# A change to a kernel

A Trainium2 kernel in Tile. Each change is traced through the code before it is run; then its result is given, and at the end why.

## The inputs

From the reference program:

~~~python
D_MODEL = 1024
BATCH = 1
SEQ = 4096
DEPTH = 1
CHUNK = 64
EPS = 1e-6
D_MIX = D_MODEL
A_WIDTH = D_MIX // 4
A_HEADS = 4
A_HEAD_DIM = A_WIDTH // A_HEADS
SGU_BLOCK = 128
B_WIDTH = D_MIX // 4
POOL_WINDOWS = (2, 4, 8, 16)
B_GROUPS = len(POOL_WINDOWS)
B_GROUP_DIM = B_WIDTH // B_GROUPS
C_WIDTH = D_MIX - A_WIDTH - B_WIDTH
C_HEADS = 8
C_HEAD_DIM = C_WIDTH // C_HEADS
CONV_WIDTH = 4
LRU_C = 8.0
SPLIT_SIZES = (A_WIDTH, A_WIDTH, A_WIDTH, B_WIDTH, B_WIDTH, C_WIDTH, C_WIDTH)
D_IN = sum(SPLIT_SIZES)
SPLIT_POINTS = tuple(int(v) for v in np.cumsum(SPLIT_SIZES)[:-1])
kernel_name = 'hybrid_sgu_pool_rglru_parallel_heads'
_drawn_inputs = setup_inputs
def setup_inputs(seed: int = 0) -> dict:
    key = jax.random.key(seed)
    ks = jax.random.split(key, 20)
    f32 = jnp.float32
    x = jax.random.normal(ks[0], (BATCH, SEQ, D_MODEL), f32)
    norm_g = 1.0 + 0.1 * jax.random.normal(ks[1], (DEPTH, D_MODEL), f32)
    w_in = jax.random.normal(ks[2], (DEPTH, D_MODEL, D_IN), f32) * D_MODEL ** -0.5
    sgu_norm_g = 1.0 + 0.1 * jax.random.normal(ks[3], (DEPTH, A_WIDTH), f32)
    sgu_w = jax.random.normal(ks[4], (DEPTH, A_HEADS, SGU_BLOCK, SGU_BLOCK), f32) * SGU_BLOCK ** -0.5
    sgu_b = 1.0 + 0.1 * jax.random.normal(ks[5], (DEPTH, A_HEADS, SGU_BLOCK), f32)
    pool_w = jax.random.normal(ks[6], (DEPTH, B_GROUPS, B_GROUP_DIM, B_GROUP_DIM), f32) * B_GROUP_DIM ** -0.5
    pool_b = 0.02 * jax.random.normal(ks[7], (DEPTH, B_WIDTH), f32)
    pool_scale = 1.0 + 0.1 * jax.random.normal(ks[8], (DEPTH, B_WIDTH), f32)
    conv_w = jax.random.normal(ks[9], (DEPTH, CONV_WIDTH, C_WIDTH), f32) * CONV_WIDTH ** -0.5
    conv_b = 0.02 * jax.random.normal(ks[10], (DEPTH, C_WIDTH), f32)
    lru_wa = jax.random.normal(ks[11], (DEPTH, C_HEADS, C_HEAD_DIM, C_HEAD_DIM), f32) * C_HEAD_DIM ** -0.5
    lru_ba = 0.02 * jax.random.normal(ks[12], (DEPTH, C_WIDTH), f32)
    lru_wx = jax.random.normal(ks[13], (DEPTH, C_HEADS, C_HEAD_DIM, C_HEAD_DIM), f32) * C_HEAD_DIM ** -0.5
    lru_bx = 0.02 * jax.random.normal(ks[14], (DEPTH, C_WIDTH), f32)
    u = jax.random.uniform(ks[15], (DEPTH, C_WIDTH), f32, 0.9, 0.999)
    a0 = u ** (1.0 / LRU_C)
    lru_lambda = jnp.log(a0) - jnp.log1p(-a0)
    branch_norm_g = 1.0 + 0.1 * jax.random.normal(ks[16], (DEPTH, D_MIX), f32)
    w_out = jax.random.normal(ks[17], (DEPTH, D_MIX, D_MODEL), f32) * D_MIX ** -0.5
    final_g = 1.0 + 0.1 * jax.random.normal(ks[18], (D_MODEL,), f32)
    return {'x': x, 'norm_g': norm_g, 'w_in': w_in, 'sgu_norm_g': sgu_norm_g, 'sgu_w': sgu_w,
            'sgu_b': sgu_b, 'pool_w': pool_w, 'pool_b': pool_b, 'pool_scale': pool_scale,
            'conv_w': conv_w, 'conv_b': conv_b, 'lru_wa': lru_wa, 'lru_ba': lru_ba,
            'lru_wx': lru_wx, 'lru_bx': lru_bx, 'lru_lambda': lru_lambda,
            'branch_norm_g': branch_norm_g, 'w_out': w_out, 'final_g': final_g}
def setup_inputs(seed=0):
    import zlib
    import numpy as np
    out = dict(_drawn_inputs(seed))
    spreads = {}
    factors = {'sgu_norm_g': 12.946, 'sgu_b': 10.163, 'pool_b': 7.492, 'lru_ba': 29.703, 'lru_bx': 26.156}
    for name, (base, spread) in spreads.items():
        noise = np.random.default_rng([zlib.crc32(name.encode()), seed]).standard_normal(out[name].shape)
        drawn = base * np.exp(spread * noise) if base else spread * noise
        out[name] = __import__('jax').numpy.asarray(drawn.astype(out[name].dtype))
    for name, factor in factors.items():
        out[name] = (out[name] * factor).astype(out[name].dtype)
    return out
~~~

## The kernel

This version passes the check below. Lines that stand in the diff are not repeated here, as marked.

~~~python
import math
from contextlib import ExitStack
import concourse.bass as bass
import concourse.tile as tile
from concourse import mybir
from concourse.bass_isa import ReduceOp
from concourse._compat import with_exitstack
from concourse.masks import make_identity
F16 = mybir.dt.float16
F32 = mybir.dt.float32
F32R = mybir.dt.float32r
I32 = mybir.dt.int32
AF = mybir.ActivationFunctionType
ALU = mybir.AluOpType
AX = mybir.AxisListType
P = 128
D = 1024
S = 4096
T = 512
NCH = S // T
KT = D // P
NB = T // P
EPS = 1e-6
WINDOWS = (2, 4, 8, 16)
# ... lines 25 to 31 stand in the diff
    nc = tc.nc
    V, A, G, PE = nc.vector, nc.scalar, nc.gpsimd, nc.tensor
    PSUM = bass.MemoryType.PSUM
    cst = ctx.enter_context(tc.tile_pool(name="cst", bufs=1))
    wts = ctx.enter_context(tc.tile_pool(name="wts", bufs=1))
    big = ctx.enter_context(tc.tile_pool(name="big", bufs=2))
    hp = ctx.enter_context(tc.tile_pool(name="hp", bufs=8))
    yp = ctx.enter_context(tc.tile_pool(name="yp", bufs=1))
    zp = ctx.enter_context(tc.tile_pool(name="zp", bufs=8))
    tmp = ctx.enter_context(tc.tile_pool(name="tmp", bufs=2))
    sml = ctx.enter_context(tc.tile_pool(name="sml", bufs=2))
    acc = ctx.enter_context(tc.tile_pool(name="acc", bufs=4, space=PSUM))
    aux = ctx.enter_context(tc.tile_pool(name="aux", bufs=4, space=PSUM))
    drm = ctx.enter_context(tc.tile_pool(name="drm", bufs=4, space=bass.MemoryType.DRAM))
    prm = cst.tile([P, NPAR], F32, name="prm")
# ... lines 47 to 54 stand in the diff
    def allmax(dst, src):
        G.partition_all_reduce(dst, src, P, ReduceOp.max)
    def col(name, n=1):
        return cst.tile([P, n], F32, name=name)
    def scr(name, n=1):
        return sml.tile([P, n], F32, name=name, bufs=2 if n < 3 else 1)
    m = scr("wm")
    V.tensor_reduce(out=m, in_=pc(NG, 8), axis=AX.X, op=ALU.max, apply_absolute_value=True)
    ma = scr("wma")
    allmax(ma, m)
    V.tensor_scalar_max(ma, ma, 1e-30)
    eg = col("eg")
    exponent(eg, ma)
    ieg = scr("ws")
# ... lines 69 to 80 stand in the diff
            for b in range(2 * NB):
                xt = zp.tile([P, T], F32, name="hz")
                nc.sync.dma_start(out=xt, in_=x[b // 2 * P:(b // 2 + 1) * P, b % 2 * T:(b % 2 + 1) * T])
                A.activation(out=xt, in_=xt, func=AF.Square, accum_out=ssq[:, b:b + 1])
            s2 = ssq.rearrange("p (b c) -> p b c", c=2)
            V.tensor_tensor(out=s2[:, :, 0], in0=s2[:, :, 0], in1=s2[:, :, 1], op=ALU.add)
            ssq = s2[:, :, 0]
        else:
            for b in range(NB):
                xt = big.tile([P, D], F32, name="big")
                nc.sync.dma_start(out=xt, in_=x[n * T + b * P:n * T + (b + 1) * P, :])
                A.activation(out=xt, in_=xt, func=AF.Square, accum_out=ssq[:, b:b + 1])
            ssq = ssq[:, 0:NB]
        rs = sml.tile([P, NB], F32, name="xrs")
        V.tensor_scalar(out=rs, in0=ssq, scalar1=1.0 / D, scalar2=EPS, op0=ALU.mult, op1=ALU.add)
        G.tensor_tensor(out=rs, in0=rs, in1=mhalf[:, 0:NB], op=ALU.pow)
        if n == 0:
            ident = work([P, P], "ext")
            make_identity(nc, ident)
            rb = work([P, NB, P], "ti")
            R = aux.tile([P, T], F32, name="aux")
            for b in range(NB):
                V.tensor_scalar(out=rb[:, b, :], in0=onf, scalar1=rs[:, b:b + 1], scalar2=None, op0=ALU.mult)
                PE.matmul(R[:, b * P:(b + 1) * P], rb[:, b, :], ident, start=True, stop=True)
            return R
        rd = drm.tile([T], F32, name="rxd")
        nc.sync.dma_start(out=rd.rearrange("(b p) -> p b", p=P), in_=rs)
        R = tmp.tile([P, T], F32, name="Rx", bufs=1)
        nc.sync.dma_start(out=R, in_=rd.partition_broadcast(P))
        return R
    def prep_h(n, R):
        hs = []
        h0 = wts.tile([P, 2, KT, T], F16, name="h0", tag="woh") if n == 0 else None
        for k in range(KT):
            tag = ("t", "a", "tr", "ti")[k % 4] if n == 0 else "t"
            xt = work([P, T], tag)
            nc.sync.dma_start(out=xt, in_=xT[k * P:(k + 1) * P, n * T:(n + 1) * T])
            if n == 0:
                hh, hl = h0[:, 0, k, :], h0[:, 1, k, :]
            else:
                hh = hp.tile([P, T], F16, name="hh")
                hl = hp.tile([P, T], F16, name="hl")
            V.scalar_tensor_tensor(out=xt, in0=xt, scalar=gp[:, k:k + 1], in1=R, op0=ALU.mult, op1=ALU.mult)
            A.copy(out=hh, in_=xt)
            (V if k % 2 else G).tensor_tensor(out=hl, in0=xt, in1=hh, op=ALU.subtract)
            hs.append((hh, hl))
        return hs
    wgh, wgl, ev, ev2 = [], [], col("ev", 9), col("ev2", 9)
    def load_group(g):
        c0 = GROUPS[g]
        m2 = scr("wm", 2)
        st = yp.tile([P, KT, 256], F32, name=f"st{g}", tag="yh" if g % 2 else "yl")
        for hf in range(2):
            t = st[:, 4 * hf:4 * hf + 4, :]
            nc.sync.dma_start(out=t, in_=w_in[hf * 512:(hf + 1) * 512, c0:c0 + 256].rearrange("(k p) c -> p k c", p=P))
            V.tensor_reduce(out=m2[:, hf:hf + 1], in_=t, axis=AX.XY, op=ALU.max, apply_absolute_value=True)
        V.tensor_tensor(out=m2[:, 0:1], in0=m2[:, 0:1], in1=m2[:, 1:2], op=ALU.max)
        ma = scr("wma")
        allmax(ma, m2[:, 0:1])
        V.tensor_scalar_max(ma, ma, 1e-30)
        e = scr("we")
        exponent(e, ma)
        s = scr("ws")
        V.reciprocal(out=s, in_=e)
        V.tensor_scalar_mul(s, s, 2.0 ** 13)
        V.tensor_scalar(out=ev[:, g:g + 1], in0=e, scalar1=eg, scalar2=2.0 ** -22, op0=ALU.mult, op1=ALU.mult)
        V.tensor_scalar_mul(ev2[:, g:g + 1], ev[:, g:g + 1], 0.5)
        hi = wts.tile([P, KT, 256], F16, name=f"wh{g}")
        lo = wts.tile([P, KT, 256], F16, name=f"wl{g}")
        for hf in range(2):
            sl = slice(hf * 4, hf * 4 + 4)
            A.mul(out=st[:, sl, :], in_=st[:, sl, :], mul=s)
            A.copy(out=hi[:, sl, :], in_=st[:, sl, :])
            G.tensor_tensor(out=lo[:, sl, :], in0=st[:, sl, :], in1=hi[:, sl, :], op=ALU.subtract)
        wgh.append(hi)
        wgl.append(lo)
    def evc(c):
        g = GI[c]
        return ev[:, g:g + 1]
    load_group(0)
# ... lines 161 to 187 stand in the diff
        sl = slice(2 * q, 2 * q + 2)
        w8 = cvw[:, 8 * q:8 * q + 8]
        V.tensor_scalar(out=w8, in0=pc(CW + 8 * q, 8), scalar1=evc(CX0 + 256 * q), scalar2=2.0 ** 20, op0=ALU.mult, op1=ALU.mult)
        mc = scr("we", 2)
        V.tensor_reduce(out=mc, in_=w8.rearrange("p (j k) -> p j k", k=4), axis=AX.X, op=ALU.add, apply_absolute_value=True)
        ab = scr("ab", 2)
        V.scalar_tensor_tensor(out=ab, in0=pc(CB + 2 * q, 2), scalar=-1.0, in1=pc(CB + 2 * q, 2), op0=ALU.mult, op1=ALU.max)
        V.scalar_tensor_tensor(out=mc, in0=mc, scalar=2.0 ** 14, in1=ab, op0=ALU.mult, op1=ALU.add)
        mc1 = scr("wm")
        V.tensor_reduce(out=mc1, in_=mc, axis=AX.X, op=ALU.max)
        mc2 = scr("wma")
        allmax(mc2, mc1)
        V.tensor_scalar_max(mc2, mc2, 1e-30)
        ic = isc[:, q:q + 1]
        exponent(ic, mc2)
        V.tensor_scalar_mul(ic, ic, 2.0 ** -14)
        sc = scr("ws")
        V.reciprocal(out=sc, in_=ic)
        V.tensor_scalar(out=w8, in0=w8, scalar1=sc, scalar2=None, op0=ALU.mult)
        V.tensor_scalar(out=cvb[:, sl], in0=pc(CB + 2 * q, 2), scalar1=sc, scalar2=None, op0=ALU.mult)
        V.tensor_scalar(out=gsc[:, q:q + 1], in0=ge, scalar1=ic, scalar2=2.0 ** -14, op0=ALU.mult, op1=ALU.mult)
    spt = work([P, 36], "a")
    nl = spt[:, 0:4]
    V.tensor_scalar_mul(nl, pc(LAM, 4), -1.0)
    na = spt[:, 4:8]
    V.tensor_tensor(out=na, in0=nl, in1=pc(LAM, 4), op=ALU.min)
    eb = spt[:, 8:12]
    V.memset(eb, math.e)
    ex = spt[:, 12:16]
    G.tensor_tensor(out=ex, in0=eb, in1=na, op=ALU.pow)
    den = spt[:, 16:20]
    V.tensor_scalar_add(den, ex, 2.0)
    V.reciprocal(out=den, in_=den)
    ss = spt[:, 20:24]
    V.tensor_tensor(out=ss, in0=ex, in1=den, op=ALU.mult)
    s2_ = spt[:, 24:28]
    V.tensor_tensor(out=s2_, in0=ss, in1=ss, op=ALU.mult)
    at = spt[:, 28:32]
    V.memset(at, 1.0 / 17)
    for k in range(15, 0, -2):
        V.tensor_tensor(out=at, in0=at, in1=s2_, op=ALU.mult)
        V.tensor_scalar_add(at, at, 1.0 / k)
    V.tensor_tensor(out=at, in0=at, in1=ss, op=ALU.mult)
    V.tensor_scalar_max(nl, nl, 0.0)
    sp = spt[:, 32:36]
    V.scalar_tensor_tensor(out=sp, in0=at, scalar=2.0, in1=nl, op0=ALU.mult, op1=ALU.add)
    sp2 = col("sp2", 4)
    V.tensor_scalar_mul(sp2, sp, 2.0)
    spm4 = col("spm4", 4)
    V.tensor_scalar_mul(spm4, sp, -4.0)
    swT = cst.tile([P, 4, P], F32, name="swT")
    nc.sync.dma_start(out=swT, in_=sgu_wT)
    G.memset(swT[64:128, :, 0:64], 0.0)
    sbT = cst.tile([P, 2, P], F32, name="sbT")
    for h in range(4):
# ... lines 243 to 268 stand in the diff
    def pool_scale():
        V.tensor_scalar(out=pk, in0=pc(PS, 2), scalar1=evc(BX0), scalar2=pe, op0=ALU.mult, op1=ALU.mult)
        V.tensor_scalar_mul(pk, pk, 2.0 ** 7)
    om = col("om", 8)
    eo, os_ = col("eo", 8), col("os", 8)
    wout = {}
    def out_extent(k):
        t = big.tile([P, D], F32, name="big")
        nc.sync.dma_start(out=t, in_=w_out[k * P:(k + 1) * P, :])
        V.tensor_reduce(out=om[:, k:k + 1], in_=t, axis=AX.X, op=ALU.max, apply_absolute_value=True)
    def load_out(k):
        if k == 0:
            wout["h"] = wts.tile([P, KT, D], F16, name="woh", tag="woh")
            wout["l"] = wts.tile([P, KT, D], F16, name="wol", tag="wol")
        t = big.tile([P, D], F32, name="big")
        nc.sync.dma_start(out=t, in_=w_out[k * P:(k + 1) * P, :])
        A.mul(out=t, in_=t, mul=os_[:, k:k + 1])
        A.copy(out=wout["h"][:, k, :], in_=t)
        G.tensor_tensor(out=wout["l"][:, k, :], in0=t, in1=wout["h"][:, k, :], op=ALU.subtract)
    so, yc = col("so"), col("yc", 8)
    def y_scales():
        V.scalar_tensor_tensor(out=eo, in0=pc(BG, 8), scalar=-1.0, in1=pc(BG, 8), op0=ALU.mult, op1=ALU.max)
        V.tensor_tensor(out=om, in0=om, in1=eo, op=ALU.mult)
        allmax(os_, om)
        V.tensor_scalar_max(os_, os_, 1e-30)
        exponent(eo, os_)
        V.reciprocal(out=os_, in_=eo)
        V.scalar_tensor_tensor(out=os_, in0=os_, scalar=2.0 ** 13, in1=pc(BG, 8), op0=ALU.mult, op1=ALU.mult)
        evm = scr("wm")
        V.tensor_tensor(out=evm, in0=evc(CZ0), in1=evc(CZ0 + 256), op=ALU.max)
        V.tensor_tensor(out=evm, in0=evm, in1=evc(BZ0), op=ALU.max)
        V.tensor_tensor(out=evm, in0=evm, in1=evc(AZ0), op=ALU.max)
        ievm = scr("wma")
        V.reciprocal(out=ievm, in_=evm)
        eom = scr("ws")
        V.tensor_reduce(out=eom, in_=eo, axis=AX.X, op=ALU.max)
        ieom = scr("we")
        V.reciprocal(out=ieom, in_=eom)
        V.tensor_scalar(out=so, in0=eom, scalar1=evm, scalar2=2.0 ** 10, op0=ALU.mult, op1=ALU.mult)
        V.tensor_scalar(out=yc, in0=eo, scalar1=ieom, scalar2=ievm, op0=ALU.mult, op1=ALU.mult)
        for k in range(KT):
            zc = AZ0 if k < 2 else BZ0 if k < 4 else CZ0 + 256 * ((k - 4) // 2)
            V.tensor_scalar(out=yc[:, k:k + 1], in0=yc[:, k:k + 1], scalar1=evc(zc), scalar2=2.0 ** -24, op0=ALU.mult, op1=ALU.mult)
        for q in range(2):
            V.tensor_scalar(out=yc[:, 4 + 2 * q:6 + 2 * q], in0=yc[:, 4 + 2 * q:6 + 2 * q], scalar1=isc[:, q:q + 1], scalar2=None, op0=ALU.mult)
    fg = cst.tile([P, D], F32, name="fg")
    nc.sync.dma_start(out=fg, in_=final_g.partition_broadcast(P))
    chist = cst.tile([P, 4, 3], F32, name="chist")
    V.memset(chist, 0.0)
    bhist = cst.tile([P, 2, 15], F32, name="bhist")
    V.memset(bhist, 0.0)
    hlast = cst.tile([P, 4], F32, name="hlast")
    V.memset(hlast, 0.0)
    def project(hs, c):
        g, o = GI[c // 256 * 256], c % 256
        p_ = acc.tile([P, T], F32, name="acc")
        i = 0
        for k in range(KT):
            hh, hl = hs[k]
            for w, h in ((wgh, hh), (wgh, hl), (wgl, hh)):
# ... lines 329 to 372 stand in the diff
        p_ = project(hs, c)
        g = GI[c // 256 * 256]
        th = work([P, T], "th")
        A.activation(out=th, in_=p_, func=AF.Tanh, scale=ev2[:, g:g + 1])
# ... lines 377 to 386 stand in the diff
        V.tensor_copy(out=ext[:, 0:3], in_=chist[:, j, :])
        A.mul(out=ext[:, 3:T + 3], in_=p_, mul=2.0 ** -20)
        V.tensor_copy(out=chist[:, j, :], in_=ext[:, T:T + 3])
        cv = work([P, T], "cv")
# ... lines 391 to 404 stand in the diff
        A.activation(out=i_, in_=pi, func=AF.Tanh, scale=gq, bias=hb[:, 4 + j:5 + j])
        A.activation(out=a_, in_=r_, func=AF.Exp, scale=spm4[:, j:j + 1], bias=spm4[:, j:j + 1])
        A.activation(out=r_, in_=r_, func=AF.Tanh, scale=sp2[:, j:j + 1], bias=sp2[:, j:j + 1])
        V.scalar_tensor_tensor(out=i_, in0=i_, scalar=1.0, in1=cv, op0=ALU.add, op1=ALU.mult)
# ... lines 409 to 422 stand in the diff
            hcs.append(h)
        return hcs
    H = 15
    def b_window(n, hs, j):
        p_ = project(hs, BX0 + P * j)
        bx = work([P, T + 16], "ext")
        V.tensor_copy(out=bx[:, 0:H], in_=bhist[:, j, :])
        A.mul(out=bx[:, H:T + H], in_=p_, mul=2.0 ** -20)
        V.tensor_copy(out=bhist[:, j, :], in_=bx[:, T:T + H])
        s = bx
        steps = (1, 2) if j == 0 else (1, 2, 4, 8)
        off = 0
        for q, d in enumerate(steps):
            off += d
            nw = work([P, T + 16], "a")
            if q == len(steps) - 1:
                V.scalar_tensor_tensor(out=nw[:, H:T + H], in0=s[:, H - d:T + H - d], scalar=pc(WM), in1=s[:, H:T + H], op0=ALU.mult, op1=ALU.add)
            else:
                V.tensor_tensor(out=nw[:, off:T + H], in0=s[:, off - d:T + H - d], in1=s[:, off:T + H], op=ALU.add)
            s = nw
        if n == 0:
            head = sml.tile([P, 16], F32, name="head", bufs=1)
            V.tensor_tensor(out=head, in0=s[:, H:H + 16], in1=pc(ICNT + 16 * j, 16), op=ALU.mult)
            V.tensor_tensor(out=head, in0=head, in1=bx[:, H:H + 16], op=ALU.subtract)
        pf = bx[:, H:T + H]
        V.scalar_tensor_tensor(out=pf, in0=s[:, H:T + H], scalar=pc(INVW + j), in1=pf, op0=ALU.mult, op1=ALU.subtract)
        if n == 0:
            V.tensor_copy(out=pf[:, 0:16], in_=head)
# ... lines 451 to 457 stand in the diff
    def a_values(hs, b2):
        g = GI[V0]
        ssq = sml.tile([P, 2], F32, name="vssq")
        p_ = acc.tile([P, 2, 256], F32, name="acc")
        vn = zp.tile([P, 2, 256], F32, name="hz")
        for b1 in range(2):
            b = 2 * b2 + b1
            i = 0
            for k in range(KT):
                hh, hl = hs[k]
                for h, w in ((hh, wgh), (hl, wgh), (hh, wgl)):
                    PE.matmul(p_[:, b1, :], h[:, b * P:(b + 1) * P], w[g][:, k, :], start=(i == 0), stop=(i == 3 * KT - 1))
                    i += 1
            A.activation(out=vn[:, b1, :], in_=p_[:, b1, :], func=AF.Square, scale=evc(V0), accum_out=ssq[:, b1:b1 + 1])
        V.tensor_scalar(out=ssq, in0=ssq, scalar1=1.0 / 256, scalar2=EPS, op0=ALU.mult, op1=ALU.add)
        G.tensor_tensor(out=ssq, in0=ssq, in1=mhalf[:, 0:2], op=ALU.pow)
        V.tensor_scalar(out=ssq, in0=ssq, scalar1=evc(V0), scalar2=None, op0=ALU.mult)
        for b1 in range(2):
            V.scalar_tensor_tensor(out=vn[:, b1, :], in0=p_[:, b1, :], scalar=ssq[:, b1:b1 + 1], in1=sgr, op0=ALU.mult, op1=ALU.mult)
        return vn
    def a_mix(vn, j):
        ps_ = aux.tile([P, NB, P], F32, name="aux")
        for b in range(NB):
            for q in range(2):
                h = 2 * j + q
                PE.matmul(ps_[64 * q:64 * q + 64, b, :], vn[b // 2][:, b % 2, 64 * h:64 * h + 64], swT[:, h, :], start=True, stop=True)
        y = zp.tile([P, T], F32, name="hz")
        V.tensor_tensor(out=y.rearrange("p (b t) -> p b t", b=NB), in0=ps_, in1=sbT[:, j, :].unsqueeze(1).broadcast_to([P, NB, P]), op=ALU.add)
        return y
    def a_gate(hs, y, j):
        p_ = project(hs, U0 + P * j)
# ... lines 489 to 512 stand in the diff
        gate(hs, CZ0, hc[0])
        if first:
# ... lines 515 to 547 stand in the diff
        zs = ya + yb + hc
        for k, R in ((4, Rc), (5, Rc), (6, Rc), (7, Rc), (2, Rb), (3, Rb), (0, Ra), (1, Ra)):
            scale_y(zs[k], k, R)
        return zs
    def ybuild(zs):
        yh = yp.tile([P, KT, T], F16, name="yh", tag="yh")
        yl = yp.tile([P, KT, T], F16, name="yl", tag="yl")
        for k in (4, 5, 6, 7, 2, 3, 0, 1):
            A.copy(out=yh[:, k, :], in_=zs[k])
            G.tensor_tensor(out=yl[:, k, :], in0=zs[k], in1=yh[:, k, :], op=ALU.subtract)
        return yh, yl
    def output(n, ys):
        for b in range(NB):
# ... lines 561 to 566 stand in the diff
                yh, yl = ys
                for k in (4, 5, 6, 7, 2, 3, 0, 1):
# ... lines 569 to 583 stand in the diff
        if n + 1 < NCH:
            R = prep_stats(n + 1)
            hs = prep_h(n + 1, R)
        if prev is not None:
            output(n - 1, prev)
        prev = ybuild(zs)
        if n == 0:
            for k in range(KT):
                load_out(k)
    output(NCH - 1, prev)
def kernel(x, norm_g, w_in, sgu_norm_g, sgu_w, sgu_b, pool_w, pool_b, pool_scale, conv_w, conv_b,
           lru_wa, lru_ba, lru_wx, lru_bx, lru_lambda, branch_norm_g, w_out, final_g):
    import numpy as np
    import concourse.bacc as bacc
    from concourse.bass_utils import run_bass_kernel_spmd
    f = np.float32
    def cols(a):
        return np.asarray(a).reshape(-1, P).T
    invw = np.zeros((P, 2), f)
    icnt = np.zeros((P, 32), f)
    for g, w in enumerate(WINDOWS):
        rows = slice(64 * (g % 2), 64 * (g % 2) + 64)
        invw[rows, g // 2] = 1.0 / w
        for t in range(16):
            icnt[rows, 16 * (g // 2) + t] = 1.0 / min(t + 1, w)
    wm = np.zeros((P, 2), f)
    wm[64:] = 1.0
# ... lines 611 to 618 stand in the diff
        "in_x": xx,
        "in_w_in": np.asarray(w_in)[0],
        "in_w_out": np.asarray(w_out)[0],
        "in_par": par,
# ... lines 623 to 630 stand in the diff
    nc = bacc.Bacc("TRN2", target_bir_lowering=False, num_devices=1)
    args = [nc.dram_tensor(k, a.shape, mybir.dt.from_np(a.dtype), kind="ExternalInput").ap() for k, a in arrays.items()]
    args.append(nc.dram_tensor("out_0", (S, D), F32, kind="ExternalOutput").ap())
    with tile.TileContext(nc, schedule_with_timeline_sim=True) as tc:
        hybrid_kernel(tc, *args)
    r = run_bass_kernel_spmd(nc, [arrays], core_ids=[0])
    return np.asarray(r.results[0]["out_0"]).reshape(1, S, D)
~~~

## The check

Each version is built for the chip and then run in the instruction-level simulator with its race detector on. The run must end, and the outputs must be finite and agree with the reference within bounds. A version can fail by a data race, a semaphore race, a deadlock, NaN or inf, wrong values, a read of memory that it has not written, or a refusal by the build. The simulator fills memory that was never written with NaN and refuses most reads of bytes that still belong to an earlier tile. Tile gives a tile its slot at its first write; tiles of one tag take their slots in the order in which the code first writes them, while other ready work may be reordered; a deadlock over slots is found when the kernel is built.

## Change 1, to the kernel above

~~~diff
--- before.py
+++ after.py
@@ -25,7 +25,7 @@
 NG, CW, CB, BA, BX, LAM, PB, PS, BG, INVW, WM, ICNT = 0, 8, 24, 28, 32, 36, 40, 42, 44, 52, 54, 56
 NPAR = ICNT + 32
 U0, V0, AZ0, BX0, BZ0, CX0, CZ0 = 0, 256, 512, 768, 1024, 1280, 1792
-GROUPS = (CX0, V0, U0, CX0 + 256, CZ0, BX0, CZ0 + 256, BZ0, AZ0)
+GROUPS = (V0, CX0, U0, CX0 + 256, CZ0, BX0, CZ0 + 256, BZ0, AZ0)
 GI = {c: i for i, c in enumerate(GROUPS)}
 @with_exitstack
 def hybrid_kernel(ctx, tc, xT, x, w_in, w_out, par, sgu_g, sgu_wT, sgu_b, pool_w, gates_w, final_g, out):
@@ -47,8 +47,10 @@
     nc.sync.dma_start(out=prm, in_=par)
     def pc(c, n=1):
         return prm[:, c:c + n]
-    ones = cst.tile([P, P], F32R, name="ones")
-    mhalf = cst.tile([P, 16], F32, name="mhalf")
+    means = cst.tile([P, 96], F32, name="means")
+    G.memset(means[:, 0:32], 1.0 / 512)
+    G.memset(means[:, 32:96], 1.0 / 256)
+    mhalf = cst.tile([P, 12], F32, name="mhalf")
     V.memset(mhalf, -0.5)
     def exponent(dst, src):
         V.tensor_single_scalar(dst.bitcast(I32), src.bitcast(I32), 0x7F800000, op=ALU.bitwise_and)
@@ -69,12 +71,11 @@
     V.reciprocal(out=ieg, in_=eg)
     gp = col("gp", 8)
     V.tensor_scalar(out=gp, in0=pc(NG, 8), scalar1=ieg, scalar2=512.0, op0=ALU.mult, op1=ALU.mult)
-    WORK = {"t": 2, "th": 1,  "a": 2, "tr": 2, "ti": 2, "cv": 1, "ext": 1, "ch": 2}
+    WORK = {"t": 2, "th": 1, "a": 2, "tr": 1, "ti": 2, "cv": 1, "ext": 2, "ch": 2, "sq": 1}
     def work(shape, tag, dt=F32):
         return tmp.tile(shape, dt, name=tag, tag=tag, bufs=WORK[tag])
     onf = work([P, P], "cv")
     G.memset(onf, 1.0)
-    G.tensor_copy(out=ones, in_=onf)
     def prep_stats(n):
         ssq = sml.tile([P, 2 * NB], F32, name="xssq")
         if n == 0:
@@ -161,27 +162,30 @@
     R = prep_stats(0)
     hs = prep_h(0, R)
     load_group(1)
+    def stacked_weights(src, hi, lo, e):
+        n = src.shape[1]
+        w = big.tile([P, n, P], F32, name="gw", tag="big")
+        nc.sync.dma_start(out=w, in_=src)
+        m = scr("wm")
+        V.tensor_reduce(out=m, in_=w, axis=AX.XY, op=ALU.max, apply_absolute_value=True)
+        ma = scr("wma")
+        allmax(ma, m)
+        V.tensor_scalar_max(ma, ma, 1e-30)
+        exponent(e, ma)
+        g = scr("ws")
+        V.reciprocal(out=g, in_=e)
+        V.tensor_scalar_mul(g, g, 2.0 ** 13)
+        A.mul(out=w, in_=w, mul=g)
+        A.copy(out=hi, in_=w)
+        G.memset(lo, 0.0)
+        for q in range(2):
+            h = slice(64 * q, 64 * q + 64)
+            G.tensor_tensor(out=lo[h, :, h], in0=w[h, :, h], in1=hi[h, :, h], op=ALU.subtract)
     cvw, cvb, isc, gsc = col("cvw", 16), col("cvb", 4), col("isc", 2), col("gsc", 2)
-    gw = work([P, 8, 64], "ti")
-    nc.sync.dma_start(out=gw, in_=gates_w)
-    gm = scr("wm")
-    V.tensor_reduce(out=gm, in_=gw, axis=AX.XY, op=ALU.max, apply_absolute_value=True)
-    gma = scr("wma")
-    allmax(gma, gm)
-    V.tensor_scalar_max(gma, gma, 1e-30)
-    ge = col("ge")
-    exponent(ge, gma)
-    gs = scr("ws")
-    V.reciprocal(out=gs, in_=ge)
-    V.tensor_scalar_mul(gs, gs, 2.0 ** 13)
     gh = cst.tile([P, 8, P], F16, name="gh")
     gl = cst.tile([P, 8, P], F16, name="gl")
-    G.memset(gh, 0.0)
-    G.memset(gl, 0.0)
-    for q in range(2):
-        ps_, cs_ = slice(64 * q, 64 * q + 64), slice(64 * q, 64 * q + 64)
-        A.mul(out=gh[ps_, :, cs_], in_=gw[ps_], mul=gs[ps_])
-        V.scalar_tensor_tensor(out=gl[ps_, :, cs_], in0=gw[ps_], scalar=gs[ps_], in1=gh[ps_, :, cs_], op0=ALU.mult, op1=ALU.subtract)
+    ge = col("ge")
+    stacked_weights(gates_w, gh, gl, ge)
     hb = col("hb", 8)
     V.tensor_scalar_mul(hb, pc(BA, 8), 0.5)
     def conv_scale(q):
@@ -243,26 +247,10 @@
         nc.sync.dma_start(out=sbT[64 * (h % 2):64 * (h % 2) + 64, h // 2, :], in_=sgu_b[h, :].partition_broadcast(64))
     sgr = cst.tile([P, 256], F32, name="sgr")
     nc.sync.dma_start(out=sgr, in_=sgu_g.partition_broadcast(P))
-    pw = work([P, 2, 64], "a")
-    nc.sync.dma_start(out=pw, in_=pool_w)
-    pm = scr("wm")
-    V.tensor_reduce(out=pm, in_=pw, axis=AX.XY, op=ALU.max, apply_absolute_value=True)
-    pma = scr("wma")
-    allmax(pma, pm)
-    V.tensor_scalar_max(pma, pma, 1e-30)
-    pe = col("pe")
-    exponent(pe, pma)
-    psx = scr("ws")
-    V.reciprocal(out=psx, in_=pe)
-    V.tensor_scalar_mul(psx, psx, 2.0 ** 13)
     ph = cst.tile([P, 2, P], F16, name="ph")
     pl = cst.tile([P, 2, P], F16, name="pl")
-    G.memset(ph, 0.0)
-    G.memset(pl, 0.0)
-    for q in range(2):
-        ps_, cs_ = slice(64 * q, 64 * q + 64), slice(64 * q, 64 * q + 64)
-        A.mul(out=ph[ps_, :, cs_], in_=pw[ps_], mul=psx[ps_])
-        V.scalar_tensor_tensor(out=pl[ps_, :, cs_], in0=pw[ps_], scalar=psx[ps_], in1=ph[ps_, :, cs_], op0=ALU.mult, op1=ALU.subtract)
+    pe = col("pe")
+    stacked_weights(pool_w, ph, pl, pe)
     pk = col("pk", 2)
     pb = col("pb", 2)
     V.tensor_tensor(out=pb, in0=pc(PB, 2), in1=pc(PS, 2), op=ALU.mult)
@@ -329,44 +317,40 @@
                 PE.matmul(p_, w[g][:, k, o:o + P], h, start=(i == 0), stop=(i == 3 * KT - 1))
                 i += 1
         return p_
-    def split3(dst, lh, ll, rh, rl):
-        PE.matmul(dst, lh, rh, start=True, stop=False)
-        PE.matmul(dst, ll, rh, start=False, stop=False)
-        PE.matmul(dst, lh, rl, start=False, stop=True)
-    def squares(ts, scales, s=None):
-        for t, sc in zip(ts, scales):
-            if s is None:
-                s = tmp.tile([P, T], F32, name="sq", bufs=1)
-                A.activation(out=s, in_=t, func=AF.Square, scale=sc)
+    def per_head(dst, wh, wl, x2):
+        for w, start in ((wh, True), (wl, False)):
+            for q in range(2):
+                h = slice(64 * q, 64 * q + 64)
+                PE.matmul(dst[h, :], w[:, h], x2[:, q, :], start=start, stop=not start)
+    def squares(ts, scale, s, first=True):
+        for i, t in enumerate(ts):
+            if first and i == 0:
+                A.activation(out=s, in_=t, func=AF.Square, scale=scale)
             else:
-                q = work([P, T], "ch")
-                A.activation(out=q, in_=t, func=AF.Square, scale=sc)
+                q = work([P, T], "th")
+                A.activation(out=q, in_=t, func=AF.Square, scale=scale)
                 G.tensor_tensor(out=s, in0=s, in1=q, op=ALU.add)
         return s
-    def parts(s):
-        sh = work([P, T], "ch", F32R)
-        A.copy(out=sh, in_=s)
-        sl = work([P, T], "ch", F32R)
-        G.tensor_tensor(out=sl, in0=s, in1=sh, op=ALU.subtract)
-        return sh, sl
-    def rms_row(parts, width):
-        sh, sl = parts
+    def rms_rows(sqs):
         ps_ = aux.tile([P, T], F32, name="aux")
-        PE.matmul(ps_, ones, sh, start=True, stop=False)
-        PE.matmul(ps_, ones, sl, start=False, stop=True)
-        R = tmp.tile([P, T], F32, name="R", bufs=1)
-        row = R[0:1, :]
-        A.copy(out=row, in_=ps_[0:1, :])
-        d1 = drm.tile([T], F32, name="d1")
-        nc.sync.dma_start(out=d1.rearrange("(o t) -> o t", o=1), in_=row)
-        q = sml.tile([P, NB], F32, name="q")
-        nc.sync.dma_start(out=q, in_=d1.rearrange("(p b) -> p b", b=NB))
-        V.tensor_scalar(out=q, in0=q, scalar1=1.0 / width, scalar2=EPS, op0=ALU.mult, op1=ALU.add)
-        G.tensor_tensor(out=q, in0=q, in1=mhalf[:, 0:NB], op=ALU.pow)
-        d2 = drm.tile([T], F32, name="d2")
-        nc.sync.dma_start(out=d2.rearrange("(p b) -> p b", b=NB), in_=q)
-        nc.sync.dma_start(out=R, in_=d2.partition_broadcast(P))
-        return R
+        for i, s in enumerate(sqs):
+            PE.matmul(ps_[32 * i:32 * i + 32, :], means[:, 32 * i:32 * i + 32], s, start=True, stop=True)
+        rows = work([P, 2, T], "tr")[0:96, 0, :]
+        A.copy(out=rows, in_=ps_[0:96, :])
+        d1 = drm.tile([3, T], F32, name="d1")
+        nc.sync.dma_start(out=d1, in_=rows[0:65:32, :])
+        q = sml.tile([P, 3, NB], F32, name="q")
+        nc.sync.dma_start(out=q, in_=d1.rearrange("r (p b) -> p r b", b=NB))
+        V.tensor_scalar(out=q, in0=q, scalar1=EPS, scalar2=None, op0=ALU.add)
+        G.tensor_tensor(out=q, in0=q, in1=mhalf.rearrange("p (r b) -> p r b", b=NB), op=ALU.pow)
+        d2 = drm.tile([3, T], F32, name="d2")
+        nc.sync.dma_start(out=d2.rearrange("r (p b) -> p r b", b=NB), in_=q)
+        Rs = []
+        for i in range(3):
+            R = work([P, T], "ti")
+            nc.sync.dma_start(out=R, in_=d2[i, :].partition_broadcast(P))
+            Rs.append(R)
+        return Rs
     def scale_y(z, k, R):
         V.scalar_tensor_tensor(out=z, in0=z, scalar=yc[:, k:k + 1], in1=R, op0=ALU.mult, op1=ALU.mult)
     def gate(hs, c, y):
@@ -377,10 +361,12 @@
         V.scalar_tensor_tensor(out=th, in0=th, scalar=1.0, in1=p_, op0=ALU.add, op1=ALU.mult)
         V.tensor_tensor(out=y, in0=y, in1=th, op=ALU.mult)
     def halves(v):
-        hl = work([P, 2, T], "ch", F16)
-        A.copy(out=hl[:, 0, :], in_=v)
-        G.tensor_tensor(out=hl[:, 1, :], in0=v, in1=hl[:, 0, :], op=ALU.subtract)
-        return hl[:, 0, :], hl[:, 1, :]
+        x2 = work([P, 2, T], "ch", F16)
+        for q in range(2):
+            h, o = slice(64 * q, 64 * q + 64), slice(64 - 64 * q, 128 - 64 * q)
+            A.copy(out=x2[h, q, :], in_=v[h])
+            G.tensor_tensor(out=x2[o, q, :], in0=v[h], in1=x2[h, q, :], op=ALU.subtract)
+        return x2
     def c_conv(hs, j):
         p_ = project(hs, CX0 + P * j)
         ext = work([P, T + 16], "ext")
@@ -391,14 +377,14 @@
         V.tensor_scalar(out=cv, in0=ext[:, 0:T], scalar1=cvw[:, 4 * j:4 * j + 1], scalar2=cvb[:, j:j + 1], op0=ALU.mult, op1=ALU.add)
         for k in range(1, 4):
             V.scalar_tensor_tensor(out=cv, in0=ext[:, k:k + T], scalar=cvw[:, 4 * j + k:4 * j + k + 1], in1=cv, op0=ALU.mult, op1=ALU.add)
-        return (cv,) + halves(cv)
-    def c_gates(j, conv):
-        cv, ch, cl = conv
+        return cv, halves(cv)
+    def c_gates(j, conv, p2):
+        cv, x2 = conv
         pr = aux.tile([P, T], F32, name="aux")
-        split3(pr, gh[:, j, :], gl[:, j, :], ch, cl)
+        per_head(pr, gh[:, j, :], gl[:, j, :], x2)
         pi = aux.tile([P, T], F32, name="aux")
-        split3(pi, gh[:, 4 + j, :], gl[:, 4 + j, :], ch, cl)
-        r_, i_, a_ = work([P, T], "tr"), work([P, T], "ti"), work([P, T + 16], "a")
+        per_head(pi, gh[:, 4 + j, :], gl[:, 4 + j, :], x2)
+        r_, i_, a_ = p2[:, j % 2, :], work([P, T], "ti"), work([P, T + 16], "a")
         a_ = a_[:, 0:T]
         gq = gsc[:, j // 2:j // 2 + 1]
         A.activation(out=r_, in_=pr, func=AF.Tanh, scale=gq, bias=hb[:, j:j + 1])
@@ -409,14 +395,13 @@
         V.scalar_tensor_tensor(out=a_, in0=a_, scalar=1.0, in1=r_, op0=ALU.add, op1=ALU.mult)
         G.tensor_scalar(out=a_, in0=a_, scalar1=-1.0, scalar2=1.0, op0=ALU.mult, op1=ALU.add)
         V.scalar_tensor_tensor(out=i_, in0=a_, scalar=1.0, in1=i_, op0=ALU.add, op1=ALU.mult)
-        return a_, r_, i_
-    def c_scan(jj, parts):
+        return a_, i_
+    def c_scan(jj, parts, p2):
+        A.activation(out=p2, in_=p2, func=AF.Sqrt, scale=0.25)
         hcs = []
-        for a_, p_, q_ in parts:
-            A.activation(out=p_, in_=p_, func=AF.Sqrt, scale=0.25)
-        for i, (a_, p_, q_) in enumerate(parts):
+        for i, (a_, q_) in enumerate(parts):
             j = 2 * jj + i
-            V.tensor_tensor(out=q_, in0=q_, in1=p_, op=ALU.mult)
+            V.tensor_tensor(out=q_, in0=q_, in1=p2[:, i, :], op=ALU.mult)
             h = zp.tile([P, T], F32, name="hz")
             V.tensor_tensor_scan(out=h, data0=a_, data1=q_, initial=hlast[:, j:j + 1], op0=ALU.mult, op1=ALU.add)
             V.tensor_copy(out=hlast[:, j:j + 1], in_=h[:, T - 1:T])
@@ -451,7 +436,7 @@
         return halves(pf)
     def b_mix(j, parts):
         py = aux.tile([P, T], F32, name="aux")
-        split3(py, ph[:, j, :], pl[:, j, :], *parts)
+        per_head(py, ph[:, j, :], pl[:, j, :], parts)
         y = zp.tile([P, T], F32, name="hz")
         A.activation(out=y, in_=py, func=AF.Identity, scale=pk[:, j:j + 1], bias=pb[:, j:j + 1])
         return y
@@ -489,24 +474,25 @@
         V.scalar_tensor_tensor(out=y, in0=p_, scalar=evc(U0), in1=y, op0=ALU.mult, op1=ALU.mult)
     def mix(n, hs):
         first = n == 0
-        if first:
+        v0 = a_values(hs, 0)
+        v1 = a_values(hs, 1)
+        if first:
+            load_group(2)
             conv_scale(0)
         c0 = c_conv(hs, 0)
-        if first:
-            load_group(2)
-        v0 = a_values(hs, 0)
-        v1 = a_values(hs, 1)
-        t0 = c_gates(0, c0)
+        ya = [a_mix((v0, v1), 0)]
+        a_gate(hs, ya[0], 0)
+        p2 = work([P, 2, T], "tr")
+        t0 = c_gates(0, c0, p2)
         c1 = c_conv(hs, 1)
         if first:
             load_group(3)
             conv_scale(1)
-        ya = [a_mix((v0, v1), j) for j in range(2)]
-        for j in range(2):
-            a_gate(hs, ya[j], j)
-        t1 = c_gates(1, c1)
-        hc = c_scan(0, (t0, t1))
-        sqc = squares(hc, [isc[:, 0:1]] * 2)
+        ya.append(a_mix((v0, v1), 1))
+        a_gate(hs, ya[1], 1)
+        t1 = c_gates(1, c1, p2)
+        hc = c_scan(0, (t0, t1), p2)
+        sqc = squares(hc, isc[:, 0:1], work([P, T], "sq"))
         if first:
             load_group(4)
         c2 = c_conv(hs, 2)
@@ -515,33 +501,31 @@
             load_group(5)
             pool_scale()
         gate(hs, CZ0 + P, hc[1])
-        t2 = c_gates(2, c2)
+        p2 = work([P, 2, T], "tr")
+        t2 = c_gates(2, c2, p2)
         c3 = c_conv(hs, 3)
         b0 = b_window(n, hs, 0)
         if first:
             load_group(6)
         b1 = b_window(n, hs, 1)
-        t3 = c_gates(3, c3)
-        hc += c_scan(1, (t2, t3))
-        sqc = squares(hc[2:], [isc[:, 1:2]] * 2, sqc)
+        t3 = c_gates(3, c3, p2)
+        hc += c_scan(1, (t2, t3), p2)
+        squares(hc[2:], isc[:, 1:2], sqc, first=False)
         if first:
             load_group(7)
         gate(hs, CZ0 + 2 * P, hc[2])
         yb = [b_mix(j, b) for j, b in enumerate((b0, b1))]
-        sqc = parts(sqc)
+        sqa = squares(ya, 1.0, work([P, T + 16], "a")[:, 0:T])
         if first:
             load_group(8)
             for k in range(8):
                 out_extent(k)
         gate(hs, CZ0 + 3 * P, hc[3])
-        Rc = rms_row(sqc, 512)
-        sqb = parts(squares(yb, [1.0, 1.0]))
+        sqb = squares(yb, 1.0, work([P, T + 16], "a")[:, 0:T])
         gate(hs, BZ0, yb[0])
-        Rb = rms_row(sqb, 256)
+        Rc, Rb, Ra = rms_rows((sqc, sqb, sqa))
         gate(hs, BZ0 + P, yb[1])
-        sqa = parts(squares(ya, [1.0, 1.0]))
         gate(hs, AZ0, ya[0])
-        Ra = rms_row(sqa, 256)
         gate(hs, AZ0 + P, ya[1])
         if first:
             y_scales()
@@ -561,6 +545,7 @@
             rows = slice(n * T + b * P, n * T + (b + 1) * P)
             xt = big.tile([P, D], F32, name="big")
             nc.sync.dma_start(out=xt, in_=x[rows, :])
+            ssq = sml.tile([P, 2], F32, name="ossq")
             for c in range(2):
                 po = acc.tile([P, 512], F32, name="acc")
                 i = 0
@@ -569,15 +554,21 @@
                     for y, w in ((yh, wout["h"]), (yl, wout["h"]), (yh, wout["l"])):
                         PE.matmul(po, y[:, k, b * P:(b + 1) * P], w[:, k, c * 512:(c + 1) * 512], start=(i == 0), stop=(i == 3 * KT - 1))
                         i += 1
-                V.scalar_tensor_tensor(out=xt[:, c * 512:(c + 1) * 512], in0=po, scalar=so, in1=xt[:, c * 512:(c + 1) * 512], op0=ALU.mult, op1=ALU.add)
-            ssq = sml.tile([P, 1], F32, name="ossq")
-            junk = work([P, D], "ch", F16)
-            A.activation(out=junk, in_=xt, func=AF.Square, accum_out=ssq)
+                xc = xt[:, c * 512:(c + 1) * 512]
+                V.scalar_tensor_tensor(out=xc, in0=po, scalar=so, in1=xc, op0=ALU.mult, op1=ALU.add)
+                junk = work([P, T], "ch", F16)
+                A.activation(out=junk, in_=xc, func=AF.Square, accum_out=ssq[:, c:c + 1])
             rs = sml.tile([P, 1], F32, name="ors")
-            V.tensor_scalar(out=rs, in0=ssq, scalar1=1.0 / D, scalar2=EPS, op0=ALU.mult, op1=ALU.add)
+            V.tensor_scalar(out=rs, in0=ssq[:, 0:1], scalar1=ssq[:, 1:2], scalar2=1.0 / D, op0=ALU.add, op1=ALU.mult)
+            V.tensor_scalar(out=rs, in0=rs, scalar1=EPS, scalar2=None, op0=ALU.add)
             G.tensor_tensor(out=rs, in0=rs, in1=mhalf[:, 0:1], op=ALU.pow)
-            V.scalar_tensor_tensor(out=xt, in0=xt, scalar=rs, in1=fg, op0=ALU.mult, op1=ALU.mult)
-            nc.sync.dma_start(out=out[rows, :], in_=xt)
+            for c in range(2):
+                cs = slice(c * 512, (c + 1) * 512)
+                V.scalar_tensor_tensor(out=xt[:, cs], in0=xt[:, cs], scalar=rs, in1=fg[:, cs], op0=ALU.mult, op1=ALU.mult)
+                if n == NCH - 1 and b == NB - 1:
+                    nc.sync.dma_start(out=out[rows, cs], in_=xt[:, cs])
+            if n < NCH - 1 or b < NB - 1:
+                nc.sync.dma_start(out=out[rows, :], in_=xt)
     prev = None
     for n in range(NCH):
         zs = mix(n, hs)
@@ -611,8 +602,9 @@
     cw = np.asarray(conv_w)[0].reshape(4, 4, P).transpose(2, 1, 0).reshape(P, 16)
     par = np.concatenate([cols(norm_g), cw, cols(conv_b), cols(lru_ba), cols(lru_bx), cols(lru_lambda),
                           cols(pool_b), cols(pool_scale), cols(branch_norm_g), invw, wm, icnt], axis=1)
-    wa = np.asarray(lru_wa)[0].reshape(4, P, 64).transpose(1, 0, 2)
-    wx = np.asarray(lru_wx)[0].reshape(4, P, 64).transpose(1, 0, 2)
+    def twice(a):
+        a = np.asarray(a).reshape(-1, 2, 64, 64)
+        return np.concatenate([a, a], axis=2).transpose(2, 0, 1, 3).reshape(P, -1, P)
     xx = np.asarray(x).reshape(S, D)
     arrays = {
         "in_xT": xx.T,
@@ -623,8 +615,8 @@
         "in_sgu_g": np.asarray(sgu_norm_g)[0],
         "in_sgu_wT": np.asarray(sgu_w)[0].transpose(2, 0, 1),
         "in_sgu_b": np.asarray(sgu_b)[0],
-        "in_pool_w": np.asarray(pool_w)[0].reshape(2, P, 64).transpose(1, 0, 2),
-        "in_gates_w": np.concatenate([wa, wx], axis=1),
+        "in_pool_w": twice(pool_w),
+        "in_gates_w": np.concatenate([twice(lru_wa), twice(lru_wx)], axis=1),
         "in_final_g": np.asarray(final_g),
     }
     arrays = {k: np.ascontiguousarray(a) for k, a in arrays.items()}
~~~

### Trace

1. The hunks in order.
- GROUPS swaps V0 and CX0.
- `ones` is replaced by `means` [128,96], and `mhalf` shrinks to 12 columns.
- WORK: `tr` 2→1, `ext` 1→2, `sq` added with 1; `a` stays 2.
- `stacked_weights` (tag `big`) fills `gh`/`gl` and `ph`/`pl`, replacing the padded 64-column loads; `ge` and `pe` move.
- `per_head` replaces `split3`; `squares` takes its buffer from the caller and its temporary from `th`; `rms_rows` replaces `parts`/`rms_row` (one `aux` bank, one `tr`, three `ti`, DRAM `d1`/`d2`).
- `halves` builds `x2` [128,2,512] F16 (tag `ch`).
- `c_gates` writes its r into a half of a shared `p2`; `c_scan` takes one Sqrt over all of `p2`.
- `b_mix` uses `per_head`.
- `mix` is reordered, with `p2` on `tr` and `sqa`/`sqb` on `a`.
- `output` splits the norm by halves.
- The host stacks weights with `twice`.

2. Group order. Is a group read before it is loaded? `load_group(0)` is V0 and `load_group(1)` is CX0. `a_values` reads index 0; `conv_scale(0)` and `c_conv` 0 and 1 read index 1; `load_group(2)` (U0) precedes `a_gate`. Index 3 precedes `c_conv(hs, 2)`, 4 precedes `gate(hs, CZ0, ...)`, 5 precedes `b_window`, 6 precedes `CZ0 + 2 * P`, 7 precedes BZ0 and 8 precedes AZ0. Every read follows its load.

3. Stacked weights. `twice` gives [128, j, 128], with rows 0–63 and 64–127 both holding the head's matrix in columns 64q..64q+63. `x2[h, q]` is the high part and `x2[o, q]` the low part; for q=0 the rows are 0–63 and 64–127, for q=1 they are swapped. `hi` times this gives wh·xh + wh·xl. `lo` is nonzero only at `lo[h, :, h]`, so it meets the high rows only and gives wl·xh. The three products of `split3` return. `gh`, `gl` and both parts of `x2` are fully written.

4. PSUM in `per_head`. The order is hi q=0, hi q=1, lo q=0, lo q=1. Does the second start clear the first half? The Trainium skill's PSUM page limits the clear to the bank in the quadrants written: q=0 writes partitions 0–63 and q=1 writes 64–127. The groups do not disturb each other. In `rms_rows` the three outputs at partitions 0, 32 and 64 lie in separate quadrants as well.

5. `rms_rows`. Means 1/512, 1/256, 1/256 match sqc, sqb, sqa. `rows[0:65:32]` takes rows 0, 32 and 64; `mhalf` 12 = 3×4 matches q's [128,3,4]. The d1 and d2 views use the same (p b) order. The values are consistent.

6. Tag `tr`, one slot. Tiles in order: first `p2`, second `p2`, `rows`. The first `p2` ends in `c_scan(0)`, before the second is written in `c_gates(2)`. Alone this is satisfiable, but the shared `p2` ties two gate sets together, and that needs following.

7. Tag `a`, two slots, first half of `mix`. `c_gates(0)` writes its a_, then `c_gates(1)` writes its a_; nothing else takes `a` between them, and both are released by the scans of `c_scan(0)`. This half runs.

8. Tag `a`, second half. Code order of first writes, up to a_ of `t3`, is:
- a_ of `t2 = c_gates(2, c2, p2)`;
- `b0 = b_window(n, hs, 0)`: steps (1, 2), so two `nw = work([P, T + 16], "a")`;
- `b1`: four more;
- a_ of `t3 = c_gates(3, c3, p2)`.

At n=0, a_ of t2 takes one slot and the first nw takes the other. The second nw is written by `V.scalar_tensor_tensor(out=nw[:, H:T + H], in0=s[...]...)`, whose s is the first nw. So the first nw cannot be released before the second has a slot. Can a_ of t2 be released in the meantime?

9. The last reader of a_ of t2 is `V.tensor_tensor_scan(out=h, data0=a_, data1=q_, ...)` in `c_scan(1, (t2, t3), p2)`. Its `q_` comes from `q_ * p2[:, 0, :]`, after `A.activation(out=p2, in_=p2, func=AF.Sqrt, scale=0.25)`. That Sqrt reads both halves, so it needs `p2[:, 1, :]` finished by `c_gates(3)`. The final write of that half is `A.activation(out=r_, in_=r_, func=AF.Tanh, ...)`, in place, and it must follow `A.activation(out=a_, in_=r_, func=AF.Exp, ...)`, which reads the earlier r_. That Exp is the first write of a_ of t3, which needs a slot of `a`.

10. Could a_ of t3 get its slot early? First writes within one tag keep code order, and six nw tiles precede it. So the second nw of b0 waits for a_ of t2; a_ of t2 waits for the scan, the scan for the joint Sqrt, the Sqrt for t3's Exp, and the Exp for its slot behind the nw tiles. The chain closes on itself.

11. Does the same count refute the earlier version, which had `a` at 2 and the same t2, b0, b1, t3 order? There each part had its own r tile and its own Sqrt: `for a_, p_, q_ in parts: A.activation(out=p_, in_=p_, ...)`. The scan of t2 needed nothing from t3, so it could be moved ahead as ready work and free a_ of t2 before the second nw. The `hz` order allows it, since h of t2 precedes h of t3 and the yb tiles. So the count of 2 was enough there, and the joint Sqrt removes that escape.

12. Remaining places, briefly. `x2` slots: c3 and b0 hold two `ch`, and b1 wants a third; c3's is freed by the `per_head` matmuls of `c_gates(3)`, which need no `a`, but those write `aux` tiles after its order in `ch` is settled, so nothing there opens the cycle. The `output` halves write `ossq` columns 0 and 1 before the sum reads them, and the final store covers both halves of the last block.

13. Weighing: no value fault or race was found in the numerics. The slot cycle over tag `a` holds in the first chunk on every schedule that keeps the tag's write order, and it is met at the build, before any run. The forecast is a deadlock over slots.

Verdict before the run: it deadlocks (chance of passing: 4 in 100).

### Result

The version deadlocked.

~~~text
DeadlockException: Deadlock detected!
Tile big_1550 (needed by I-1551, InstDMACopy from kernel.py::272) is waiting for a slot of tag 'big' (without tag= or offset=, a tile's tag is its name) of pool 'big' (bufs=2); all of that tag's slots are held by big_1540, big_1545.
Tile woh_1538 (needed by I-1543, InstTensorCopy from kernel.py::274) is waiting for a slot of tag 'woh' (without tag= or offset=, a tile's tag is its name) of pool 'wts' (bufs=1); all of that tag's slots are held by h0_178.
Tile ext_1721 (needed by I-1722, InstTensorCopy from kernel.py::373) is waiting for a slot of tag 'ext' (without tag= or offset=, a tile's tag is its name) of pool 'tmp' (bufs=2); all of that tag's slots are held by ext_1058, ext_990.
Tile a_996 (needed by I-997, InstTensorScalarPtr from kernel.py::424) is waiting for a slot of tag 'a' (without tag= or offset=, a tile's tag is its name) of pool 'tmp' (bufs=2); all of that tag's slots are held by a_917, a_994.
Tile acc_1349 (needed by I-1350, InstMatmult from kernel.py::317) is waiting for a slot of tag 'acc' (without tag= or offset=, a tile's tag is its name) of pool 'acc' (bufs=4); all of that tag's slots are held by acc_1140, acc_1237, acc_1271, acc_1320.
Tile t_2437 (needed by I-2438, InstDMACopy from kernel.py::118) is waiting for a slot of tag 't' (without tag= or offset=, a tile's tag is its name) of pool 'tmp' (bufs=2); all of that tag's slots are held by t_2423, t_2430.
If the tiles on a line above must be live at the same time, raise bufs= for their tag or give some of them another tag.
  line 626, in kernel: with tile.TileContext(nc, schedule_with_timeline_sim=True) as tc:
~~~

## Trying a fix

Steps 8 to 10 found this fault. On the message's `a` line, `a_917` is the scan input of `t2`, `a_994` the first `nw` of `b0`, and `a_996` its second, refused with bufs=2. The `ext` holders `ext_990` and `ext_1058` fit the two stalled windows.

~~~diff
--- before.py
+++ after.py
@@ -505,9 +505,9 @@
         t2 = c_gates(2, c2, p2)
         c3 = c_conv(hs, 3)
+        t3 = c_gates(3, c3, p2)
         b0 = b_window(n, hs, 0)
         if first:
             load_group(6)
         b1 = b_window(n, hs, 1)
-        t3 = c_gates(3, c3, p2)
         hc += c_scan(1, (t2, t3), p2)
         squares(hc[2:], isc[:, 1:2], sqc, first=False)
~~~

Both `a_` tiles now precede every `nw`, so the joint Sqrt and both scans can finish and free the two slots, with no added SBUF. The orders of `acc`, `aux`, `hz` and `ch` do not change. The remaining risk is a fault the deadlock hid, chiefly the Pool memset of `lo` followed by a Pool write starting at partition 64. It is not likely to outweigh the cure. Chance of passing: 80 in 100.

The patched version passed the check.

The run confirms that moving `t3 = c_gates(3, c3, p2)` ahead of both windows cures the deadlock with the joint Sqrt and two slots kept. The patched version was not run on a chip. It gives up overlap: the first `nw` now waits for a scan behind the gates of `t3`. The pass answers the forecast's Pool worry in the simulator: `G.memset(lo, 0.0)` and the later write of `lo[h, :, h]` from partition 64 put different cores on the same partitions, and the race detector reported nothing.

## Why change 1 failed

The rule that decides the case is Tile's own: tiles of one tag are first written in the order in which the code writes them, so ready work cannot take a slot ahead of an earlier tile of its tag. Before the change each part had its own Sqrt, which let the first scan run and release its slot without anything from `t3`.

On a chip. The build stops while the instructions are being ordered, so no program exists and nothing reaches a chip.

The trace in hindsight. Steps 8 to 10 decided it, and step 11 correctly names what protected the earlier kernel.

Step 6 is false in "Tiles in order: first `p2`, second `p2`, `rows`": in the first chunk `prep_h` writes two `tr` tiles before them, at k = 2 and k = 6. They are free by then, so the finding stands.

Step 12 is false in "c3 and b0 hold two `ch`": the `halves(pf)` of b0 needs its second `nw`, the blocked tile, so b0 takes no `ch` slot before the deadlock.

The recounts in steps 8 and 10 hold: two plus four `nw` tiles. The failing build stopped before any values were computed. The patched version passed with the arithmetic of steps 3 to 5 unchanged, which bears out their value findings in the simulator.

To carry over. When separate per-part operations are merged into one over a shared tile, list the first writes of each limited tag between the parts, and check whether an early part's slot is now held until a later part that stands behind those writes.
